# A change to a kernel

A Trainium2 kernel in raw Bass. Each change is traced through the code before it is run; then its result is given, and at the end why.

## The inputs

From the reference program:

~~~python
D_MODEL = 1024
BATCH = 1
SEQ = 512
DEPTH = 2
RET_HEADS = 4
RET_DK = 64
RET_DV = 128
RET_THETA = 10000.0
ATT_HEADS = 4
ATT_DIM = 64
ROPE_THETA = 500000.0
ROPE_DIMS = ATT_DIM // 4
DILATED_BRANCHES = ((128, 1), (512, 4), (2048, 16))
ATT_BLOCK = 128
MLSTM_HEADS = 4
MLSTM_DIM = 64
CONV_WIDTH = 4
CHUNK = 128
MIX_WIDTH = RET_HEADS * RET_DV + ATT_HEADS * ATT_DIM + MLSTM_HEADS * MLSTM_DIM
IN_SPLITS = (RET_HEADS * RET_DK, RET_HEADS * RET_DK, RET_HEADS * RET_DV, RET_HEADS * RET_DV,
             ATT_HEADS * ATT_DIM, ATT_HEADS * ATT_DIM, ATT_HEADS * ATT_DIM,
             MLSTM_HEADS * MLSTM_DIM, MLSTM_HEADS * MLSTM_DIM, MLSTM_HEADS * MLSTM_DIM,
             MLSTM_HEADS * MLSTM_DIM, MLSTM_HEADS, MLSTM_HEADS)
W_IN_COLS = sum(IN_SPLITS)
PEER_HEADS = 8
PEER_NKEYS = 128
PEER_EXPERTS = PEER_NKEYS * PEER_NKEYS
PEER_QDIM = 256
PEER_TOPK = 16
PEER_TOKEN_BLOCK = 128
PLE_DIM = 256
DN_ALPHA = (2 * DEPTH) ** 0.25
LN_EPS = 1e-5
def setup_inputs(seed: int = 0) -> dict:
    key = jax.random.key(seed)
    ks = jax.random.split(key, 24)
    nrm = lambda k, shape, s: jax.random.normal(k, shape, jnp.float32) * s
    mls_q = MLSTM_HEADS * MLSTM_DIM
    b_if = jnp.concatenate([
        nrm(ks[4], (DEPTH, MLSTM_HEADS), 0.1),
        jnp.broadcast_to(jnp.linspace(3.0, 6.0, MLSTM_HEADS), (DEPTH, MLSTM_HEADS)) + nrm(ks[5], (DEPTH, MLSTM_HEADS), 0.1),
    ], axis=-1)
    return {
        "x": nrm(ks[0], (BATCH, SEQ, D_MODEL), 1.0),
        "p": nrm(ks[1], (DEPTH, BATCH, SEQ, PLE_DIM), 1.0),
        "w_in": nrm(ks[2], (DEPTH, D_MODEL, W_IN_COLS), D_MODEL ** -0.5),
        "conv_w": nrm(ks[3], (DEPTH, CONV_WIDTH, 2 * mls_q), CONV_WIDTH ** -0.5),
        "b_if": b_if,
        "ret_norm_g": 1.0 + nrm(ks[6], (DEPTH, RET_HEADS * RET_DV), 0.02),
        "mlstm_norm_g": 1.0 + nrm(ks[7], (DEPTH, mls_q), 0.02),
        "w_out": nrm(ks[8], (DEPTH, MIX_WIDTH, D_MODEL), MIX_WIDTH ** -0.5 * DN_BETA),
        "ln1_g": 1.0 + nrm(ks[9], (DEPTH, D_MODEL), 0.02),
        "ln1_b": nrm(ks[10], (DEPTH, D_MODEL), 0.02),
        "peer_wq": nrm(ks[11], (DEPTH, D_MODEL, PEER_HEADS * PEER_QDIM), D_MODEL ** -0.5),
        "peer_keys": nrm(ks[12], (DEPTH, PEER_HEADS, 2, PEER_NKEYS, PEER_QDIM // 2), (PEER_QDIM // 2) ** -0.5),
        "peer_u": nrm(ks[13], (DEPTH, PEER_EXPERTS, D_MODEL), D_MODEL ** -0.5),
        "peer_v": nrm(ks[14], (DEPTH, PEER_EXPERTS, D_MODEL), DN_BETA),
        "ple_wg": nrm(ks[15], (DEPTH, D_MODEL, D_MODEL), D_MODEL ** -0.5),
        "ple_bg": nrm(ks[16], (DEPTH, D_MODEL), 0.02),
        "ple_wp": nrm(ks[17], (DEPTH, PLE_DIM, D_MODEL), PLE_DIM ** -0.5 * DN_BETA),
        "ln2_g": 1.0 + nrm(ks[18], (DEPTH, D_MODEL), 0.02),
        "ln2_b": nrm(ks[19], (DEPTH, D_MODEL), 0.02),
    }
def setup_inputs(seed=0):
    import zlib
    import numpy as np
    out = dict(_drawn_inputs(seed))
    spreads = {}
    factors = {'mlstm_norm_g': 3.024, 'ple_bg': 7.134, 'ret_norm_g': 2.677}
    for name, (base, spread) in spreads.items():
        noise = np.random.default_rng([zlib.crc32(name.encode()), seed]).standard_normal(out[name].shape)
        drawn = base * np.exp(spread * noise) if base else spread * noise
        out[name] = __import__('jax').numpy.asarray(drawn.astype(out[name].dtype))
    for name, factor in factors.items():
        out[name] = (out[name] * factor).astype(out[name].dtype)
    return out
~~~

## The kernel

This version passes the check below. Parts that the changes do not touch are left out, as marked.

~~~python
import math
from contextlib import ExitStack
import numpy as np
import concourse.bass as bass
from concourse import mybir
F32 = mybir.dt.float32
U32 = mybir.dt.uint32
ALU = mybir.AluOpType
ACT = mybir.ActivationFunctionType
AX_X = mybir.AxisListType.X
P = 128
DEPTH, SEQ, D = 2, 512, 1024
NB = SEQ // P
KT = D // P
H = 4
DK, DV = 64, 128
AD = 64
ROPE_HALF = AD // 4 // 2
GROUPS = {
    "ret_qk": (0, 512), "ret_v": (512, 512), "ret_g": (1024, 512), "att_qk": (1536, 512),
    "att_v": (2048, 256), "ml_qk": (2304, 512), "ml_vo": (2816, 512),
}
GATE_COL = 3328
W_ORDER = ["ret_qk", "ret_v", "att_qk", "att_v", "ml_qk", "ml_vo", "ret_g"]
PH, NKEYS, QD, TOPK = 8, 128, 256, 16
EXPERTS = NKEYS * NKEYS
PLE = 256
ALPHA = (2 * DEPTH) ** 0.25
EPS = 1e-5
NEG = -1e30
LOWEST = -3.0e38
TRI = [(NB - i) * P for i in range(NB)]
TRI_AT = [sum(TRI[:i]) for i in range(NB)]
STRIPS = sum(TRI)
ROWS_AT = [sum((i + 1) * P for i in range(j)) for j in range(NB)]
UR, VR, DR = 8, TOPK, 4
PC = D // NB
MIXER_STEPS = (
# ... lines 39 to 57 left out
BANKS_OF = {
# ... lines 59 to 63 left out
def bank_turns():
    used, turns = [0, 0], {}
    for step, i in MIXER_STEPS:
        ring, n = BANKS_OF.get(step, (0, 0))
        for j in range(n):
            turns[step, i, j] = (4 * ring + used[ring] % 4, used[ring] // 4 + 1)
            used[ring] += 1
    return turns
def tables():
    pos = np.arange(SEQ, dtype=np.float32)
    def rope(half, theta):
        inv = np.float32(theta) ** (-np.arange(half, dtype=np.float32) / np.float32(half))
        ang = pos[:, None] * inv[None, :]
        c, s = np.cos(ang), np.sin(ang)
        lay = lambda t: t.reshape(NB, P, 2 * half).transpose(1, 0, 2).reshape(P, -1)
        return lay(np.concatenate([c, c], 1)), lay(np.concatenate([-s, s], 1))
    row, col = np.arange(P)[:, None], np.arange(SEQ)[None, :]
    after = col - row
# ... lines 82 to 93 left out
    keep = f(np.eye(P), np.ones((P, P)), np.tile(np.arange(TOPK), (P, 1)))
# ... lines 95 to 97 left out
def build(nc, a, out):
    turns = bank_turns()
    keep_w, mixer_w = a["keep"].shape[1], a["mixer"].shape[1]
    with ExitStack() as ctx:
        def sb(name, shape, dt=F32):
            return ctx.enter_context(nc.sbuf_tensor(name, shape, dt))
        def sem(name):
            return ctx.enter_context(nc.semaphore(name))
        keep = sb("keep", [P, keep_w])
        ident, ones, iota16 = keep[:, 0:P], keep[:, P:2 * P], keep[:, 2 * P:2 * P + TOPK]
        x = sb("x", [P, NB, D])
        xT = sb("xT", [P, KT, SEQ])
        acc = sb("acc", [P, NB, D])
        ln = sb("ln", [P, 4, D])
# ... lines 112 to 114 left out
        gate_b = sb("gate_b", [H, 2])
        gate_w = sb("gate_w", [P, KT, 2 * H])
        stats = sb("stats", [P, 16, 6])
        lnst = sb("lnst", [P, 2, 6])
        mv = sb("mv", [P, 16, 2])
        rstd = sb("rstd", [P, 16])
        lnmv = sb("lnmv", [P, 2])
        lnr = sb("lnr", [P, 1])
        ARENA = 34816
        arena = sb("arena", [P, ARENA])
        at = [0]
        def take(n):
            at[0] += n
            assert at[0] <= ARENA, at[0]
            return arena[:, at[0] - n:at[0]]
        WB = KT * 512
# ... lines 131 to 133 left out
        def part(n):
            o[0] += n
            return mixt[:, o[0] - n:o[0]]
# ... lines 137 to 165 left out
        PADW = SEQ + 3
# ... lines 167 to 169 left out
        VLATE = 2 * WB // D
# ... lines 171 to 175 left out
        wq = take(KT * QD).rearrange("p (k c) -> p k c", k=KT)
# ... lines 177 to 179 left out
        pT = take(2 * SEQ).rearrange("p (k t) -> p k t", k=2)
        wp = take(2 * PC).rearrange("p (k c) -> p k c", k=2)
        bg = take(D)
# ... lines 183 to 204 left out
        bank = [ctx.enter_context(nc.psum_tensor(f"bank{n}", [P, 512], F32)) for n in range(8)]
# ... lines 206 to 213 left out
        ret_qkT_ready, ret_v_ready, att_qkT_ready, att_v_ready = (sem(n) for n in ("ret_qkT_ready", "ret_v_ready", "att_qkT_ready", "att_v_ready"))
        pad_filled, conv_done, ml_qkT_ready, ml_v_ready, ml_o_ready, ml_o_scaled = (sem(n) for n in ("pad_filled", "conv_done", "ml_qkT_ready", "ml_v_ready", "ml_o_ready", "ml_o_scaled"))
        gate_abs, gate_log, gates_ready, gate_cols_ready, gate_exp = (sem(n) for n in ("gate_abs", "gate_log", "gates_ready", "gate_cols_ready", "gate_exp"))
        ret_strip, ret_raw, var_ready, std_ready, ret_normed = (sem(n) for n in ("ret_strip", "ret_raw", "var_ready", "std_ready", "ret_normed"))
        att_masked, att_probs, att_probsT, att_done = (sem(n) for n in ("att_masked", "att_probs", "att_probsT", "att_done"))
        ml_expo, ml_weight, ml_strip, mix_ml = (sem(n) for n in ("ml_expo", "ml_weight", "ml_strip", "mix_ml"))
        ret_silu, mix_ret = sem("ret_silu"), sem("mix_ret")
        mixT_ready, x1_ready, x1T_ready = sem("mixT_ready"), sem("x1_ready"), sem("x1T_ready")
        acc_started = sem("acc_started")
        wq_in, keys_in, ple_in = sem("wq_in"), sem("keys_in"), sem("ple_in")
        q_full, q_ready, scored, chosen_rows, gexp_ready = (sem(n) for n in ("q_full", "q_ready", "scored", "chosen_rows", "gexp_ready"))
        u_free, v_free = sem("u_free"), sem("v_free")
        first_q_full, first_q_ready = sem("first_q_full"), sem("first_q_ready")
        gelu_done, wgt_ready, diag_ready, y_added = (sem(n) for n in ("gelu_done", "wgt_ready", "diag_ready", "y_added"))
        ple_full, ple_gate, ple_added = sem("ple_full"), sem("ple_gate"), sem("ple_added")
        held = sem("held")
        arrived = sem("arrived")
        u_in = [sem(f"u_in{n}") for n in range(UR)]
# ... lines 232 to 235 left out
        def number(s):
            return s.num if hasattr(s, "num") else int(s)
        layer_range = range(number(first), number(arrived) + 1)
        assert not any(number(s) in layer_range for s in (*u_in, *v_in, layer_done, passed, keep_in, x_in, out_done))
        flat = {n: a[n].rearrange("l r c -> (l r) c") for n in ("w_in", "w_out", "peer_wq", "ple_wg", "ple_wp", "pT")}
        def fill(e, step, i, n=0):
            b, turn = turns[step, i, n]
            if turn > 1:
                e.wait_ge(bank_free[b], turn - 1)
            return bank[b]
        def filled(step, i, n=0):
            return bank_full[turns[step, i, n][0]]
        def step_done(step, i, n=0):
            b, turn = turns[step, i, n]
            return bank_full[b], turn
        def read(e, step, i, n=0):
            b, turn = turns[step, i, n]
            e.wait_ge(bank_full[b], turn)
            return bank[b]
        def freed(step, i, n=0):
            return bank_free[turns[step, i, n][0]]
        def end_layer(e, layer, lead=False):
            e.sem_inc(arrived, 1)
            if lead:
                e.wait_ge(arrived, 5)
                e.sem_clear(layer_range)
                e.sem_inc(layer_done, 1)
            e.wait_ge(layer_done, layer + 1)
            e.sem_inc(passed, 1)
        def group_load(n):
            buf = wbuf[n % 2]
            if n < len(W_ORDER):
                c, w = GROUPS[W_ORDER[n]]
                return "w_in", c, w, 0, KT, buf[:, 0:KT * w].rearrange("p (k c) -> p k c", k=KT)
            half = n - len(W_ORDER)
            return "w_out", 0, D, half * KT // 2, KT // 2, buf.rearrange("p (k c) -> p k c", k=KT // 2)
        def weight(name):
            n = W_ORDER.index(name)
            w = GROUPS[name][1]
            return wbuf[n % 2][:, 0:KT * w].rearrange("p (k c) -> p k c", k=KT), w_in_sem[n % 2], 16 * (n // 2 + 1)
        def out_weight(half):
            n = len(W_ORDER) + half
            return wbuf[n % 2].rearrange("p (k c) -> p k c", k=KT // 2), w_in_sem[n % 2], 16 * (n // 2 + 1)
        block = ctx.enter_context(nc.Block())
        @block.sync
        def _(e):
            e.dma_start(keep[:, :], a["keep"]).then_inc(keep_in, 16)
            xr = a["x"].rearrange("(b p) d -> p b d", p=P)
            e.dma_start(x[:, :, :], xr).then_inc(x_in, 16)
            with e.Fori(0, DEPTH) as l:
                for n in range(len(W_ORDER) + 2):
                    name, c, w, k0, nk, dst = group_load(n)
                    if n >= 2:
                        b, turn = turns[W_ORDER[n - 2], NB - 1, 0]
                        e.wait_ge(bank_full[b], turn)
                    src = flat[name][bass.ds(l * D + k0 * P, nk * P), c:c + w]
                    e.dma_start(dst, src.rearrange("(k p) c -> p k c", p=P)).then_inc(w_in_sem[n % 2], 16)
                    if n == 1:
                        e.dma_start(mixt, a["mixer"]).then_inc(tables_in, 16)
                    if n == 3:
                        for n in range(4):
                            e.dma_start(ln[:, n, :], a["ln"].rearrange("l n d -> (l n) d")[bass.ds(l * 4 + n, 1), :].to_broadcast([P, D])).then_inc(params_in, 16)
                        e.dma_start(normg[:, :], a["norm_g"][bass.ds(l, 1), :].to_broadcast([P, H * DV + H * AD])).then_inc(params_in, 16)
                e.wait_ge(mix_ml, NB)
                e.wait_ge(mix_ret, NB)
                e.dma_start(wq, flat["peer_wq"][bass.ds(l * D, D), 0:QD].rearrange("(k p) c -> p k c", p=P)).then_inc(wq_in, 16)
                keys_at = a["keysT"].rearrange("l h c x n -> (l h c) (x n)")
                e.dma_start(keys.rearrange("p x n -> p (x n)"), keys_at[bass.ds(l * (PH * P), P), :]).then_inc(keys_in, 16)
                e.dma_start(pT, flat["pT"][bass.ds(l * PLE, PLE), :].rearrange("(k p) t -> p k t", p=P)).then_inc(ple_in, 16)
                e.dma_start(bg[0:1, :], a["ple_bg"][bass.ds(l, 1), :]).then_inc(ple_in, 16)
                wq_cols = flat["peer_wq"].rearrange("r (h c) -> h r c", h=PH)
                with e.Fori(0, PH - 1) as h:
                    e.wait_ge(q_full, h + 1)
                    e.dma_start(wq, wq_cols[bass.ds(h + 1, 1), bass.ds(l * D, D), :].rearrange("o (k p) c -> p (o k) c", p=P)).then_inc(wq_in, 16)
                    e.wait_ge(scored, h * NB + NB)
                    e.dma_start(keys.rearrange("p x n -> p (x n)"), keys_at[bass.ds((l * PH + h + 1) * P, P), :]).then_inc(keys_in, 16)
                for c in range(NB):
                    e.wait_ge(q_full, PH) if c == 0 else e.wait_ge(ple_full, c)
                    e.dma_start(wq, flat["ple_wg"][bass.ds(l * D, D), c * PC:(c + 1) * PC].rearrange("(k p) c -> p k c", p=P)).then_inc(ple_in, 16)
                    e.dma_start(wp, flat["ple_wp"][bass.ds(l * PLE, PLE), c * PC:(c + 1) * PC].rearrange("(k p) c -> p k c", p=P)).then_inc(ple_in, 16)
                end_layer(e, l)
            outr = out.rearrange("(b p) d -> p b d", p=P)
            e.dma_start(outr, x[:, :, :]).then_inc(out_done, 16)
            e.wait_ge(out_done, 16)
        @block.gpsimd
        def _(e):
            with e.Fori(0, DEPTH) as l:
                for b in range(NB):
                    e.memset(ml_v[:, b, :, AD:AD + 1], 1.0).then_inc(vones_set, 1)
                for step, i in MIXER_STEPS:
                    if step == "ret_qk":
                        if i >= 2:
                            e.wait_ge(*step_done("ret_tr", i - 2))
                        e.wait_ge(rope_terms, i + 1)
                        e.tensor_tensor(rot[i % 2], rot[i % 2], rot_b[i % 2], ALU.add).then_inc(rot_rows, 1)
                    elif step == "ret_pv" and i == H - 1:
                        e.wait_ge(*step_done("ret_pv", i))
                        for n in range(4):
                            e.memset(pads[n][:, 0:3], 0.0).then_inc(pads_clear, 1)
                    elif step == "ml_vo":
                        e.wait_ge(params_in, 80)
                        e.wait_ge(ml_o_ready, i + 1)
                        e.tensor_tensor(ml_o[:, i, :], ml_o[:, i, :], normg[:, H * DV:], ALU.mult).then_inc(ml_o_scaled, 1)
                    elif step == "ret_g":
                        e.wait_ge(ret_silu, i + 1)
                        e.tensor_tensor(ret_gate[:, i, :], ret_gate[:, i, :], normg[:, 0:H * DV], ALU.mult)
                        e.drain()
                        e.wait_ge(ret_normed, 1)
                        e.tensor_tensor(acc[:, i, 0:H * DV], acc[:, i, 0:H * DV], ret_gate[:, i, :], ALU.mult).then_inc(mix_ret, 1)
                def gather(table, ring, landed, free, h, b, ks):
                    for k in ks:
                        e.wait_ge(free, h * (NB * TOPK) + (b * TOPK + k + 1))
                        e.sem_inc(held, 1)
                        s = k % len(ring)
                        e.indirect_dma_start(ring[s], None, table, bass.IndirectOffsetOnAxis(ap=rows[:, b, k:k + 1], axis=0)).then_inc(landed[s], 16)
                U = (a["peer_u"], urow, u_in, u_free)
                V = (a["peer_v"], vrow, v_in, v_free)
                def gathers(h, first_head=False):
                    for b in range(NB):
                        e.wait_ge(chosen_rows, h * NB + (b + 1))
                        if first_head and b == 0:
                            gather(*U, h, b, range(UR))
                            gather(*V, h, b, range(VR - VLATE))
                            gather(*U, h, b, range(UR, TOPK))
                            gather(*V, h, b, range(VR - VLATE, TOPK))
                        else:
                            gather(*U, h, b, range(TOPK))
                            gather(*V, h, b, range(TOPK))
                gathers(0, first_head=True)
                with e.Fori(1, PH) as h:
                    gathers(h)
                end_layer(e, l, lead=True)
        @block.scalar
        def _(e):
            e.wait_ge(keep_in, 16)
            with e.Fori(0, DEPTH) as l:
# ... lines 372 to 375 left out
                for step, i in MIXER_STEPS:
# ... lines 377 to 404 left out
                    elif step == "ret_pv":
                        src = read(e, step, i).rearrange("p (b c) -> p b c", b=NB)
                        e.copy(acc[:, :, i * DV:(i + 1) * DV], src).then_inc(freed(step, i), 1)
                        e.drain()
                        e.sem_inc(ret_raw, 1)
                    elif step == "ret_norm":
                        e.wait_ge(var_ready, 1)
                        e.sqrt(rstd[:, :], rstd[:, :]).then_inc(std_ready, 1)
                    elif step == "gate_cols":
                        e.wait_ge(gate_cols_ready, 1)
                        e.activation(gcols[:, 1, :, :], gcols[:, 1, :, :], ACT.Exp, scale=-1.0).then_inc(gate_exp, 1)
# ... lines 416 to 442 left out
                        e.activation(ret_gate[:, i, :], read(e, step, i)[:, :], ACT.Silu).then_inc(freed(step, i), 1)
                        e.drain()
                        e.sem_inc(ret_silu, 1)
                    elif step == "ml_norm":
                        e.wait_ge(var_ready, 2)
                        e.sqrt(rstd[:, :], rstd[:, :]).then_inc(std_ready, 1)
                    elif step == "mix_tr" :
                        src = read(e, step, i, 1).rearrange("p (k t) -> p k t", k=4)
                        e.copy(xT[:, 4:8, i * P:(i + 1) * P], src).then_inc(freed(step, i, 1), 1)
                        e.drain()
                        e.sem_inc(mixT_ready, 1)
                    elif step == "out":
                        e.wait_ge(var_ready, 3 + i)
                        e.sqrt(lnr[:, :], lnr[:, :]).then_inc(std_ready, 1)
                    elif step == "x1_tr":
                        for n in range(2):
                            src = read(e, step, i, n).rearrange("p (k t) -> p k t", k=4)
                            e.copy(xT[:, 4 * n:4 * n + 4, i * P:(i + 1) * P], src).then_inc(freed(step, i, n), 1)
                        e.drain()
                        e.sem_inc(x1T_ready, 1)
# ... lines 463 to 466 left out
                def queries():
                    for n in range(2):
                        e.copy(qT[:, n, :], bank[4 + n][:, :])
                    e.drain()
                    e.sem_inc(q_ready, 1)
                def choice(b):
                    e.activation(gexp[:, b, :], gexp[:, b, :], ACT.Exp, bias=neg_best[:, b:b + 1], accum_out=gsum[:, b:b + 1]).then_inc(gexp_ready, 1)
# ... lines 474 to 478 left out
                def head(h, more):
                    for b in range(NB):
                        n = h * NB + b
                        e.wait_ge(u_free, n * TOPK + (UR + TOPK))
                        e.activation(act_d, dots[:, b % 2, :], ACT.Gelu).then_inc(gelu_done, 1)
                        if more or b == 0:
                            e.wait_ge(chosen_rows, n + NB)
                            choice((b + NB - 1) % NB)
                        if b == 0 and more:
                            e.wait_ge(q_full, h + 2)
                            queries()
                        if not more:
                            e.wait_ge(ple_full, b + 1)
                            if b > 0:
                                e.wait_ge(ple_added, b)
                            for m in range(2):
                                ins = e.activation(ple_s[:, m * 512:(m + 1) * 512], bank[4 + m][:, :], ACT.Sigmoid)
                            ins.then_inc(ple_gate, 1)
                        e.wait_ge(wgt_ready, n + 1)
                        for k in range(TOPK):
                            e.wait_ge(v_free, n * TOPK + (VR + k - DR + 1))
                            e.activation(diag[:, k % DR, :], ident, ACT.Copy, scale=wgt[:, b % 2, k:k + 1]).then_inc(diag_ready, 1)
                with e.Fori(0, PH - 1) as h:
                    head(h, True)
                head(PH - 1, False)
                for b in range(NB):
                    e.wait_ge(var_ready, 2 + NB + b + 1)
                    e.sqrt(lnr[:, :], lnr[:, :]).then_inc(std_ready, 1)
                end_layer(e, l)
        @block.vector
        def _(e):
            e.wait_ge(keep_in, 16)
            def head_norm(at_col, width, kind):
                for h in range(H):
                    for b in range(NB):
                        e.bn_stats(stats[:, h * NB + b, :], acc[:, b, at_col + h * width:at_col + (h + 1) * width])
                e.drain()
                for n in range(H * NB):
                    e.bn_aggr(mv[:, n, :], stats[:, n, :])
                e.drain()
                e.tensor_scalar(rstd[:, :], mv[:, :, 1], EPS, None, ALU.add).then_inc(var_ready, 1)
                e.wait_ge(std_ready, 1 + kind)
                e.reciprocal(rstd[:, :], rstd[:, :])
                e.drain()
                for h in range(H):
                    for b in range(NB):
                        n = h * NB + b
                        v = acc[:, b, at_col + h * width:at_col + (h + 1) * width]
                        e.tensor_scalar(v, v, mv[:, n, 0:1], rstd[:, n:n + 1], ALU.subtract, ALU.mult)
            def layer_norm(rows_, g, count, done):
                for n in range(2):
                    e.bn_stats(lnst[:, n, :], rows_[:, n * 512:(n + 1) * 512])
                e.drain()
                e.bn_aggr(lnmv[:, :], lnst[:, :, :].rearrange("p n c -> p (n c)"))
                e.drain()
                e.tensor_scalar(lnr[:, :], lnmv[:, 1:2], EPS, None, ALU.add).then_inc(var_ready, 1)
                e.wait_ge(std_ready, count)
                e.reciprocal(lnr[:, :], lnr[:, :])
                e.drain()
                e.tensor_scalar(rows_, rows_, lnmv[:, 0:1], lnr[:, 0:1], ALU.subtract, ALU.mult)
                e.drain()
                e.tensor_tensor(rows_, rows_, ln[:, g, :], ALU.mult)
                e.drain()
                return e.tensor_tensor(done, rows_, ln[:, g + 1, :], ALU.add)
            e.memset(layer_row[:, :], 0.0)
            e.drain()
            with e.Fori(0, DEPTH) as l:
# ... lines 546 to 593 left out
                def dot_products(h, b):
                    n = h * NB + b
                    for k in range(TOPK):
                        s = k % UR
                        e.wait_ge(u_in[s], (l * (PH * NB) + n) * (16 * TOPK // UR) + 16 * (k // UR + 1))
                        e.tensor_tensor_reduce(urow[s], urow[s], x[:, b, :], 1.0, 0.0, ALU.mult, ALU.add, dots[:, b % 2, k:k + 1]).then_inc(u_free, 1)
                    e.drain()
                for step, i in MIXER_STEPS:
# ... lines 602 to 668 left out
                        e.sem_inc(att_qkT_ready, 1)
                    elif step == "ret_norm":
                        e.wait_ge(ret_raw, H)
                        head_norm(0, DV, 0)
                        e.drain()
                        e.sem_inc(ret_normed, 1)
                    elif step == "gate_cols":
# ... lines 676 to 732 left out
                    elif step == "ml_pv":
# ... lines 734 to 744 left out
                        c = H * (DV + AD) + i * AD
                        e.tensor_tensor(acc[:, :, c:c + AD], src[:, :, 0:AD], mden.unsqueeze(2).to_broadcast([P, NB, AD]), ALU.mult).then_inc(freed(step, i), 1)
                        e.drain()
                    elif step == "ml_norm":
                        c = H * (DV + AD)
                        head_norm(c, AD, 1)
                        e.drain()
                        e.wait_ge(ml_o_scaled, NB)
                        for b in range(NB):
                            e.tensor_tensor(acc[:, b, c:], acc[:, b, c:], ml_o[:, b, :], ALU.mult).then_inc(mix_ml, 1)
                    elif step == "mix_tr":
                        src = read(e, step, i, 0).rearrange("p (k t) -> p k t", k=4)
# ... lines 757 to 759 left out
                    elif step == "out":
# ... lines 761 to 765 left out
                        for n in range(2):
                            v = x[:, i, n * 512:(n + 1) * 512]
                            e.scalar_tensor_tensor(v, v, ALPHA, read(e, step, i, n)[:, :], ALU.mult, ALU.add).then_inc(freed(step, i, n), 1)
                        e.drain()
                        layer_norm(x[:, i, :], 0, 3 + i, x[:, i, :]).then_inc(x1_ready, 1)
                        e.drain()
                    elif step == "first_q" and i < NB - 1:
                        if i == 0:
# ... lines 774 to 776 left out
                def add_y(n, b):
                    v = acc[:, b, :]
                    for m in range(2):
                        ins = e.tensor_tensor(v[:, m * 512:(m + 1) * 512], v[:, m * 512:(m + 1) * 512], bank[2 * (b % 2) + m][:, :], ALU.add)
                    ins.then_inc(y_added, 1)
                    e.drain()
                def head(h, more, add_first=True):
                    for b in range(NB):
                        n = h * NB + b
                        if b > 0 or add_first:
                            dot_products(h, b)
                        if more or b == 0:
                            c = (b + NB - 1) % NB
                            e.wait_ge(scored, h * NB + (NB if b == 0 else 2 * NB))
                            if b > 0 or add_first:
                                e.wait_ge(v_free, n * TOPK + VR)
                            e.sem_inc(held, 1)
                            choose(c)
                        e.wait_ge(gexp_ready, n + 1)
                        e.reciprocal(grec, gsum[:, b:b + 1])
                        e.drain()
                        e.wait_ge(gelu_done, n + 1)
                        e.scalar_tensor_tensor(wgt[:, b % 2, :], act_d, grec[:, 0:1], gexp[:, b, :], ALU.mult, ALU.mult).then_inc(wgt_ready, 1)
                        e.drain()
                        if b > 0 or add_first:
                            e.wait_ge(v_free, n * TOPK + VR)
                            add_y(n, (b + NB - 1) % NB)
                        if not more:
                            e.wait_ge(ple_gate, b + 1)
                            for m in range(2):
                                v = ple_s[:, m * 512:(m + 1) * 512]
                                e.tensor_tensor(v, v, bank[6 + m][:, :], ALU.mult)
                            e.drain()
                            v = acc[:, :, b * PC:(b + 1) * PC]
                            e.tensor_tensor(v, v, ple_s.rearrange("p (b c) -> p b c", b=NB), ALU.add).then_inc(ple_added, 1)
                            e.drain()
                e.wait_ge(acc_started, NB)
                head(0, True, add_first=False)
                with e.Fori(1, PH - 1) as h:
                    head(h, True)
                head(PH - 1, False)
                for b in range(NB):
                    if b == NB - 1:
                        e.wait_ge(v_free, PH * NB * TOPK + VR)
                        add_y(PH * NB, b)
                    layer_norm(acc[:, b, :], 2, 2 + NB + b + 1, x[:, b, :])
                    e.drain()
                e.tensor_scalar(layer_row[:, :], layer_row[:, :], float(EXPERTS), None, ALU.add)
                e.drain()
                end_layer(e, l)
        @block.tensor
        def _(e):
            e.wait_ge(keep_in, 16)
            e.wait_ge(x_in, 16)
            def project(step, i, w):
                wt, landed, count = weight(step)
                if i == 0:
                    e.wait_ge(landed, count)
                if (step, i) == ("ret_qk", 0):
                    e.wait_ge(xT_ready, KT)
                ps = fill(e, step, i)
                for k in range(KT):
                    ins = e.matmul(ps[:, 0:w], xT[:, k, i * P:(i + 1) * P], wt[:, k, :], start=(k == 0), stop=(k == KT - 1))
                ins.then_inc(filled(step, i), 1)
            def transposes(step, i, n, srcs):
                ps = fill(e, step, i, n)
                for m, src in enumerate(srcs):
                    ins = e.transpose(ps[:, m * P:(m + 1) * P], src, ident)
                ins.then_inc(filled(step, i, n), 1)
            def half(t, g, h, lo, hi):
                r = (h % 2) * 64
                return t[r:r + 64, g + h // 2, lo:hi]
            with e.Fori(0, DEPTH) as l:
                def query():
                    for n in range(2):
                        for k in range(KT):
                            ins = e.matmul(bank[4 + n][:, :], wq[:, k, n * P:(n + 1) * P], xT[:, k, :], start=(k == 0), stop=(k == KT - 1))
                    ins.then_inc(q_full, 1)
                def score(b):
                    for s in range(2):
                        c = (b // 2) * 256 + s * NKEYS
                        ins = e.matmul(bank[6 + b % 2][:, c:c + NKEYS], qT[:, s, b * P:(b + 1) * P], keys[:, s, :], start=True, stop=True)
                    ins.then_inc(scored, 1)
                for step, i in MIXER_STEPS:
# ... lines 861 to 965 left out
                    elif step == "first_q":
# ... lines 967 to 982 left out
                        if i >= 2:
                            e.wait_ge(chosen_rows, i - 1)
                        score(i)
                def head(h, more, first_head=False):
                    if more:
                        e.wait_ge(wq_in, h * 16 + 32)
                        if not first_head:
                            e.wait_ge(q_ready, h)
                        query()
                    for b in range(NB):
                        n = h * NB + b
                        if not more:
                            e.wait_ge(ple_in, 16 * (2 + 2 * (b + 1)))
                            if b == 0:
                                e.wait_ge(chosen_rows, PH * NB)
                            else:
                                e.wait_ge(ple_added, b)
                            for t in range(NB):
                                g = bank[4 + t // 2][:, (t % 2) * PC:(t % 2 + 1) * PC]
                                for k in range(KT):
                                    e.matmul(g, xT[:, k, t * P:(t + 1) * P], wq[:, k, :], start=(k == 0), stop=False)
                                e.matmul(g, ones[0:1, :], bg[0:1, b * PC:(b + 1) * PC], start=False, stop=True)
                                v = bank[6 + t // 2][:, (t % 2) * PC:(t % 2 + 1) * PC]
                                for k in range(2):
                                    ins = e.matmul(v, pT[:, k, t * P:(t + 1) * P], wp[:, k, :], start=(k == 0), stop=(k == 1))
                            ins.then_inc(ple_full, 1)
                        if not (first_head and b < 2):
                            e.wait_ge(y_added, h * NB + (b - 1)) if first_head or b > 0 else e.wait_ge(y_added, h * NB - 1)
                        for k in range(TOPK):
                            e.wait_ge(v_in[k], (l * (PH * NB) + n) * 16 + 16)
                            e.wait_ge(diag_ready, n * TOPK + (k + 1))
                            for m in range(2):
                                ins = e.matmul(bank[2 * (b % 2) + m][:, :], diag[:, k % DR, :], vrow[k][:, m * 512:(m + 1) * 512], start=(k == 0), stop=(k == TOPK - 1))
                            ins.then_inc(v_free, 1)
                        if b == 0 and more:
                            e.wait_ge(q_ready, h + 1)
                            e.wait_ge(keys_in, h * 16 + 32)
                            e.wait_ge(chosen_rows, h * NB + NB)
                            for c in range(NB):
                                score(c)
                head(0, True, first_head=True)
                with e.Fori(1, PH - 1) as h:
                    head(h, True)
                head(PH - 1, False)
                end_layer(e, l)
def kernel(**inputs):
    import concourse.bacc as _bacc
    from concourse.bass_utils import run_bass_kernel_spmd as _run
    i = {n: np.asarray(v) for n, v in inputs.items()}
    keep, mixer = tables()
    c = np.ascontiguousarray
    arrays = {
        "keep": keep,
        "mixer": mixer,
        "x": c(i["x"][0]),
        "pT": c(i["p"][:, 0].transpose(0, 2, 1)),
        "w_in": c(i["w_in"]),
        "conv_w": c(i["conv_w"].reshape(DEPTH, 4, 4, P).transpose(0, 3, 2, 1).reshape(DEPTH, P, 16)),
        "gate_b": c(i["b_if"].reshape(DEPTH, 2, H).transpose(0, 2, 1)),
        "norm_g": c(np.concatenate([i["ret_norm_g"], i["mlstm_norm_g"]], 1)),
        "w_out": c(i["w_out"]),
        "ln": c(np.stack([i["ln1_g"], i["ln1_b"], i["ln2_g"], i["ln2_b"]], 1)),
        "peer_wq": c(i["peer_wq"]),
        "keysT": c(i["peer_keys"].transpose(0, 1, 4, 2, 3)),
        "peer_u": c(i["peer_u"].reshape(DEPTH * EXPERTS, D)),
        "peer_v": c(i["peer_v"].reshape(DEPTH * EXPERTS, D)),
        "ple_wg": c(i["ple_wg"]),
        "ple_bg": c(i["ple_bg"]),
        "ple_wp": c(i["ple_wp"]),
    }
    nc = _bacc.Bacc("TRN2", target_bir_lowering=False, num_devices=1)
    aps = {n: nc.dram_tensor(f"in_{n}", v.shape, F32, kind="ExternalInput").ap() for n, v in arrays.items()}
    out = nc.dram_tensor("out", (SEQ, D), F32, kind="ExternalOutput").ap()
    build(nc, aps, out)
    r = _run(nc, [{f"in_{n}": v for n, v in arrays.items()}], core_ids=[0])
    return r.results[0]["out"].reshape(1, SEQ, D)
~~~

## The check

Each version is built for the chip and then run in the instruction-level simulator with its race detector on. The run must end, and the outputs must be finite and agree with the reference within bounds. A version can fail by a data race, a semaphore race, a deadlock, NaN or inf, wrong values, a read of memory that it has not written, or a refusal by the build. The simulator fills memory that was never written with NaN and refuses most reads of bytes that still belong to an earlier tile.

## Change 1, to the kernel above

~~~diff
--- before.py
+++ after.py
@@ -115,11 +115,8 @@
         gate_b = sb("gate_b", [H, 2])
         gate_w = sb("gate_w", [P, KT, 2 * H])
         stats = sb("stats", [P, 16, 6])
-        lnst = sb("lnst", [P, 2, 6])
         mv = sb("mv", [P, 16, 2])
         rstd = sb("rstd", [P, 16])
-        lnmv = sb("lnmv", [P, 2])
-        lnr = sb("lnr", [P, 1])
         ARENA = 34816
         arena = sb("arena", [P, ARENA])
         at = [0]
@@ -220,12 +217,14 @@
         ret_silu, mix_ret = sem("ret_silu"), sem("mix_ret")
         mixT_ready, x1_ready, x1T_ready = sem("mixT_ready"), sem("x1_ready"), sem("x1T_ready")
         acc_started = sem("acc_started")
-        wq_in, keys_in, ple_in = sem("wq_in"), sem("keys_in"), sem("ple_in")
+        wq_in, keys_in = sem("wq_in"), sem("keys_in")
+        pT_in, ple_wg_in, ple_wp_in = sem("pT_in"), sem("ple_wg_in"), sem("ple_wp_in")
         q_full, q_ready, scored, chosen_rows, gexp_ready = (sem(n) for n in ("q_full", "q_ready", "scored", "chosen_rows", "gexp_ready"))
         u_free, v_free = sem("u_free"), sem("v_free")
         first_q_full, first_q_ready = sem("first_q_full"), sem("first_q_ready")
         gelu_done, wgt_ready, diag_ready, y_added = (sem(n) for n in ("gelu_done", "wgt_ready", "diag_ready", "y_added"))
-        ple_full, ple_gate, ple_added = sem("ple_full"), sem("ple_gate"), sem("ple_added")
+        ple_gate_full, ple_value_full = sem("ple_gate_full"), sem("ple_value_full")
+        ple_gate, ple_added = sem("ple_gate"), sem("ple_added")
         held = sem("held")
         arrived = sem("arrived")
         u_in = [sem(f"u_in{n}") for n in range(UR)]
@@ -301,8 +300,8 @@
                 e.dma_start(wq, flat["peer_wq"][bass.ds(l * D, D), 0:QD].rearrange("(k p) c -> p k c", p=P)).then_inc(wq_in, 16)
                 keys_at = a["keysT"].rearrange("l h c x n -> (l h c) (x n)")
                 e.dma_start(keys.rearrange("p x n -> p (x n)"), keys_at[bass.ds(l * (PH * P), P), :]).then_inc(keys_in, 16)
-                e.dma_start(pT, flat["pT"][bass.ds(l * PLE, PLE), :].rearrange("(k p) t -> p k t", p=P)).then_inc(ple_in, 16)
-                e.dma_start(bg[0:1, :], a["ple_bg"][bass.ds(l, 1), :]).then_inc(ple_in, 16)
+                e.dma_start(pT, flat["pT"][bass.ds(l * PLE, PLE), :].rearrange("(k p) t -> p k t", p=P)).then_inc(pT_in, 16)
+                e.dma_start(bg[0:1, :], a["ple_bg"][bass.ds(l, 1), :]).then_inc(pT_in, 16)
                 wq_cols = flat["peer_wq"].rearrange("r (h c) -> h r c", h=PH)
                 with e.Fori(0, PH - 1) as h:
                     e.wait_ge(q_full, h + 1)
@@ -310,9 +309,11 @@
                     e.wait_ge(scored, h * NB + NB)
                     e.dma_start(keys.rearrange("p x n -> p (x n)"), keys_at[bass.ds((l * PH + h + 1) * P, P), :]).then_inc(keys_in, 16)
                 for c in range(NB):
-                    e.wait_ge(q_full, PH) if c == 0 else e.wait_ge(ple_full, c)
-                    e.dma_start(wq, flat["ple_wg"][bass.ds(l * D, D), c * PC:(c + 1) * PC].rearrange("(k p) c -> p k c", p=P)).then_inc(ple_in, 16)
-                    e.dma_start(wp, flat["ple_wp"][bass.ds(l * PLE, PLE), c * PC:(c + 1) * PC].rearrange("(k p) c -> p k c", p=P)).then_inc(ple_in, 16)
+                    e.wait_ge(q_full, PH) if c == 0 else e.wait_ge(ple_gate_full, c)
+                    e.dma_start(wq, flat["ple_wg"][bass.ds(l * D, D), c * PC:(c + 1) * PC].rearrange("(k p) c -> p k c", p=P)).then_inc(ple_wg_in, 16)
+                    if c > 0:
+                        e.wait_ge(ple_value_full, c)
+                    e.dma_start(wp, flat["ple_wp"][bass.ds(l * PLE, PLE), c * PC:(c + 1) * PC].rearrange("(k p) c -> p k c", p=P)).then_inc(ple_wp_in, 16)
                 end_layer(e, l)
             outr = out.rearrange("(b p) d -> p b d", p=P)
             e.dma_start(outr, x[:, :, :]).then_inc(out_done, 16)
@@ -446,14 +447,14 @@
                     elif step == "ml_norm":
                         e.wait_ge(var_ready, 2)
                         e.sqrt(rstd[:, :], rstd[:, :]).then_inc(std_ready, 1)
-                    elif step == "mix_tr" :
+                    elif step == "out":
+                        e.wait_ge(var_ready, 3 + i)
+                        e.sqrt(rstd[:, 0:1], rstd[:, 0:1]).then_inc(std_ready, 1)
+                    elif step == "mix_tr":
                         src = read(e, step, i, 1).rearrange("p (k t) -> p k t", k=4)
                         e.copy(xT[:, 4:8, i * P:(i + 1) * P], src).then_inc(freed(step, i, 1), 1)
                         e.drain()
                         e.sem_inc(mixT_ready, 1)
-                    elif step == "out":
-                        e.wait_ge(var_ready, 3 + i)
-                        e.sqrt(lnr[:, :], lnr[:, :]).then_inc(std_ready, 1)
                     elif step == "x1_tr":
                         for n in range(2):
                             src = read(e, step, i, n).rearrange("p (k t) -> p k t", k=4)
@@ -488,7 +489,7 @@
                             e.wait_ge(q_full, h + 2)
                             queries()
                         if not more:
-                            e.wait_ge(ple_full, b + 1)
+                            e.wait_ge(ple_gate_full, b + 1)
                             if b > 0:
                                 e.wait_ge(ple_added, b)
                             for m in range(2):
@@ -498,17 +499,19 @@
                         for k in range(TOPK):
                             e.wait_ge(v_free, n * TOPK + (VR + k - DR + 1))
                             e.activation(diag[:, k % DR, :], ident, ACT.Copy, scale=wgt[:, b % 2, k:k + 1]).then_inc(diag_ready, 1)
+                            if not more and b == NB - 1 and k == TOPK // 2:
+                                e.wait_ge(var_ready, 3 + NB)
+                                e.sqrt(rstd[:, 0:NB - 1], rstd[:, 0:NB - 1]).then_inc(std_ready, 1)
                 with e.Fori(0, PH - 1) as h:
                     head(h, True)
                 head(PH - 1, False)
-                for b in range(NB):
-                    e.wait_ge(var_ready, 2 + NB + b + 1)
-                    e.sqrt(lnr[:, :], lnr[:, :]).then_inc(std_ready, 1)
+                e.wait_ge(var_ready, 4 + NB)
+                e.sqrt(rstd[:, 0:1], rstd[:, 0:1]).then_inc(std_ready, 1)
                 end_layer(e, l)
         @block.vector
         def _(e):
             e.wait_ge(keep_in, 16)
-            def head_norm(at_col, width, kind):
+            def head_norm(at_col, width, count):
                 for h in range(H):
                     for b in range(NB):
                         e.bn_stats(stats[:, h * NB + b, :], acc[:, b, at_col + h * width:at_col + (h + 1) * width])
@@ -517,7 +520,7 @@
                     e.bn_aggr(mv[:, n, :], stats[:, n, :])
                 e.drain()
                 e.tensor_scalar(rstd[:, :], mv[:, :, 1], EPS, None, ALU.add).then_inc(var_ready, 1)
-                e.wait_ge(std_ready, 1 + kind)
+                e.wait_ge(std_ready, count)
                 e.reciprocal(rstd[:, :], rstd[:, :])
                 e.drain()
                 for h in range(H):
@@ -525,21 +528,24 @@
                         n = h * NB + b
                         v = acc[:, b, at_col + h * width:at_col + (h + 1) * width]
                         e.tensor_scalar(v, v, mv[:, n, 0:1], rstd[:, n:n + 1], ALU.subtract, ALU.mult)
-            def layer_norm(rows_, g, count, done):
-                for n in range(2):
-                    e.bn_stats(lnst[:, n, :], rows_[:, n * 512:(n + 1) * 512])
+            def layer_norm(src, g, count, dst):
+                w = len(src)
+                for m, rows_ in enumerate(src):
+                    for n in range(2):
+                        e.bn_stats(stats[:, 2 * m + n, :], rows_[:, n * 512:(n + 1) * 512])
                 e.drain()
-                e.bn_aggr(lnmv[:, :], lnst[:, :, :].rearrange("p n c -> p (n c)"))
+                for m in range(w):
+                    e.bn_aggr(mv[:, m, :], stats[:, 2 * m:2 * m + 2, :].rearrange("p n c -> p (n c)"))
                 e.drain()
-                e.tensor_scalar(lnr[:, :], lnmv[:, 1:2], EPS, None, ALU.add).then_inc(var_ready, 1)
+                e.tensor_scalar(rstd[:, 0:w], mv[:, 0:w, 1], EPS, None, ALU.add).then_inc(var_ready, 1)
+                for m, rows_ in enumerate(src):
+                    e.scalar_tensor_tensor(rows_, rows_, mv[:, m, 0:1], ln[:, g, :], ALU.subtract, ALU.mult)
                 e.wait_ge(std_ready, count)
-                e.reciprocal(lnr[:, :], lnr[:, :])
+                e.reciprocal(rstd[:, 0:w], rstd[:, 0:w])
                 e.drain()
-                e.tensor_scalar(rows_, rows_, lnmv[:, 0:1], lnr[:, 0:1], ALU.subtract, ALU.mult)
-                e.drain()
-                e.tensor_tensor(rows_, rows_, ln[:, g, :], ALU.mult)
-                e.drain()
-                return e.tensor_tensor(done, rows_, ln[:, g + 1, :], ALU.add)
+                for m, rows_ in enumerate(src):
+                    ins = e.scalar_tensor_tensor(dst[m], rows_, rstd[:, m:m + 1], ln[:, g + 1, :], ALU.mult, ALU.add)
+                return ins
             e.memset(layer_row[:, :], 0.0)
             e.drain()
             with e.Fori(0, DEPTH) as l:
@@ -669,7 +675,7 @@
                         e.sem_inc(att_qkT_ready, 1)
                     elif step == "ret_norm":
                         e.wait_ge(ret_raw, H)
-                        head_norm(0, DV, 0)
+                        head_norm(0, DV, 1)
                         e.drain()
                         e.sem_inc(ret_normed, 1)
                     elif step == "gate_cols":
@@ -747,7 +753,7 @@
                         e.drain()
                     elif step == "ml_norm":
                         c = H * (DV + AD)
-                        head_norm(c, AD, 1)
+                        head_norm(c, AD, 2)
                         e.drain()
                         e.wait_ge(ml_o_scaled, NB)
                         for b in range(NB):
@@ -767,7 +773,7 @@
                             v = x[:, i, n * 512:(n + 1) * 512]
                             e.scalar_tensor_tensor(v, v, ALPHA, read(e, step, i, n)[:, :], ALU.mult, ALU.add).then_inc(freed(step, i, n), 1)
                         e.drain()
-                        layer_norm(x[:, i, :], 0, 3 + i, x[:, i, :]).then_inc(x1_ready, 1)
+                        layer_norm([x[:, i, :]], 0, 3 + i, [x[:, i, :]]).then_inc(x1_ready, 1)
                         e.drain()
                     elif step == "first_q" and i < NB - 1:
                         if i == 0:
@@ -803,6 +809,7 @@
                             add_y(n, (b + NB - 1) % NB)
                         if not more:
                             e.wait_ge(ple_gate, b + 1)
+                            e.wait_ge(ple_value_full, b + 1)
                             for m in range(2):
                                 v = ple_s[:, m * 512:(m + 1) * 512]
                                 e.tensor_tensor(v, v, bank[6 + m][:, :], ALU.mult)
@@ -815,12 +822,11 @@
                 with e.Fori(1, PH - 1) as h:
                     head(h, True)
                 head(PH - 1, False)
-                for b in range(NB):
-                    if b == NB - 1:
-                        e.wait_ge(v_free, PH * NB * TOPK + VR)
-                        add_y(PH * NB, b)
-                    layer_norm(acc[:, b, :], 2, 2 + NB + b + 1, x[:, b, :])
-                    e.drain()
+                layer_norm([acc[:, b, :] for b in range(NB - 1)], 2, 3 + NB, [x[:, b, :] for b in range(NB - 1)])
+                e.wait_ge(v_free, PH * NB * TOPK + VR)
+                add_y(PH * NB, NB - 1)
+                layer_norm([acc[:, NB - 1, :]], 2, 4 + NB, [x[:, NB - 1, :]])
+                e.drain()
                 e.tensor_scalar(layer_row[:, :], layer_row[:, :], float(EXPERTS), None, ALU.add)
                 e.drain()
                 end_layer(e, l)
@@ -983,6 +989,29 @@
                         if i >= 2:
                             e.wait_ge(chosen_rows, i - 1)
                         score(i)
+                def embedding_gate(c):
+                    e.wait_ge(ple_wg_in, 16 * (c + 1))
+                    if c == 0:
+                        e.wait_ge(pT_in, 32)
+                    else:
+                        e.wait_ge(ple_gate, c)
+                    for t in range(NB):
+                        g = bank[4 + t // 2][:, (t % 2) * PC:(t % 2 + 1) * PC]
+                        for k in range(KT):
+                            e.matmul(g, xT[:, k, t * P:(t + 1) * P], wq[:, k, :], start=(k == 0), stop=False)
+                        ins = e.matmul(g, ones[0:1, :], bg[0:1, c * PC:(c + 1) * PC], start=False, stop=True)
+                    ins.then_inc(ple_gate_full, 1)
+                def embedding_value(c):
+                    e.wait_ge(ple_wp_in, 16 * (c + 1))
+                    if c == 0:
+                        e.wait_ge(chosen_rows, PH * NB)
+                    else:
+                        e.wait_ge(ple_added, c)
+                    for t in range(NB):
+                        v = bank[6 + t // 2][:, (t % 2) * PC:(t % 2 + 1) * PC]
+                        for k in range(2):
+                            ins = e.matmul(v, pT[:, k, t * P:(t + 1) * P], wp[:, k, :], start=(k == 0), stop=(k == 1))
+                    ins.then_inc(ple_value_full, 1)
                 def head(h, more, first_head=False):
                     if more:
                         e.wait_ge(wq_in, h * 16 + 32)
@@ -992,20 +1021,7 @@
                     for b in range(NB):
                         n = h * NB + b
                         if not more:
-                            e.wait_ge(ple_in, 16 * (2 + 2 * (b + 1)))
-                            if b == 0:
-                                e.wait_ge(chosen_rows, PH * NB)
-                            else:
-                                e.wait_ge(ple_added, b)
-                            for t in range(NB):
-                                g = bank[4 + t // 2][:, (t % 2) * PC:(t % 2 + 1) * PC]
-                                for k in range(KT):
-                                    e.matmul(g, xT[:, k, t * P:(t + 1) * P], wq[:, k, :], start=(k == 0), stop=False)
-                                e.matmul(g, ones[0:1, :], bg[0:1, b * PC:(b + 1) * PC], start=False, stop=True)
-                                v = bank[6 + t // 2][:, (t % 2) * PC:(t % 2 + 1) * PC]
-                                for k in range(2):
-                                    ins = e.matmul(v, pT[:, k, t * P:(t + 1) * P], wp[:, k, :], start=(k == 0), stop=(k == 1))
-                            ins.then_inc(ple_full, 1)
+                            embedding_value(b)
                         if not (first_head and b < 2):
                             e.wait_ge(y_added, h * NB + (b - 1)) if first_head or b > 0 else e.wait_ge(y_added, h * NB - 1)
                         for k in range(TOPK):
@@ -1014,6 +1030,8 @@
                             for m in range(2):
                                 ins = e.matmul(bank[2 * (b % 2) + m][:, :], diag[:, k % DR, :], vrow[k][:, m * 512:(m + 1) * 512], start=(k == 0), stop=(k == TOPK - 1))
                             ins.then_inc(v_free, 1)
+                        if not more and b < NB - 1:
+                            embedding_gate(b + 1)
                         if b == 0 and more:
                             e.wait_ge(q_ready, h + 1)
                             e.wait_ge(keys_in, h * 16 + 32)
@@ -1023,6 +1041,7 @@
                 head(0, True, first_head=True)
                 with e.Fori(1, PH - 1) as h:
                     head(h, True)
+                embedding_gate(0)
                 head(PH - 1, False)
                 end_layer(e, l)
 def kernel(**inputs):
~~~

### Trace

1. The hunks in order.
- Buffers: `lnst`, `lnmv`, `lnr` removed; SBUF shrinks.
- Semaphores: `ple_in` becomes `pT_in`, `ple_wg_in`, `ple_wp_in`; `ple_full` becomes `ple_gate_full`, `ple_value_full`.
- sync: pT and bg count on `pT_in`. The wq load waits `ple_gate_full`, the wp load `ple_value_full`.
- scalar: the `out` branch moves and takes the root of `rstd[:, 0:1]`; the sigmoid waits `ple_gate_full`. One sqrt of `rstd[:, 0:3]` sits in the last diag loop at k=8, and one of `rstd[:, 0:1]` after it.
- vector: `head_norm` takes a count. `layer_norm` takes lists, uses `stats`, `mv`, `rstd`, and fuses its arithmetic. It waits `ple_value_full`. The tail norms rows 0..2, then row 3.
- tensor: `embedding_gate` (banks 4, 5) and `embedding_value` (banks 6, 7) are split; gate 0 runs before head 7, gate b+1 after block b.

2. Semaphore placement. Net three more are created. All five new ones are created before `arrived = sem("arrived")`, so `layer_range = range(number(first), number(arrived) + 1)` should cover them; `first` is in left-out lines. The total is not printed, though the named ones are far below 256.

3. Counts of `var_ready`. `head_norm(0, DV, 1)` gives 1, `head_norm(c, AD, 2)` gives 2, and `out` gives 3..6 with i=0..3. The tail gives 7 and 8. Scalar waits `3 + i`, then `3 + NB` = 7, then `4 + NB` = 8. Vector waits `std_ready` at 1, 2, 3..6, 7, 8. Each engine alternates, so both agree. Reordering `elif` branches does not change the step order.

4. Arithmetic of `layer_norm`. The existing call `scalar_tensor_tensor(v, v, ALPHA, bank, mult, add)` shows the operand order. The first fused op is (row − mean)·g, the second (…)·rstd + b, with `ln[:, g + 1, :]`. That equals the old formula. The scalars `mv[:, m, 0:1]` and `rstd[:, m:m + 1]` are [P,1], as `grec[:, 0:1]` was. With w=3, `stats` slots 0..5 of 16 are used, `mv[:, 0:3, 1]` is [P,3], and `rstd[:, 0:3]` matches. With w=1 both are [P,1].

5. Same-engine hazards inside it. The Trainium skill's VectorE page says its pipeline flush does not make a read after write safe. bn_stats to bn_aggr has a drain; bn_aggr to the `rstd` write has a drain; the first fused op reads `mv` after that drain. The first fused op writes rows that the second reads: `e.drain()` after the reciprocal separates them, and it covers `rstd` too. The statistics read the rows before two drains, so the in-place overwrite is later.

6. Are `stats`, `mv`, `rstd` free when reused? Both `head_norm` calls are followed by `e.drain()`, and so is `layer_norm` in `out`. In the tail, the first call ends with undrained second ops reading `rstd[:, 0:3]`. Next comes `add_y(PH * NB, NB - 1)`, ending in `e.drain()`, before `stats`, `mv` and `rstd` are written again. The row 3 call is followed by a drain before `end_layer`.

7. Tail data. Row 0 gets its last y at n=29, row 1 at n=30, row 2 at n=31. The embedding column block b=3 is added to all rows before the tail and drained. So rows 0..2 are complete when normed. Row 3 waits `v_free` ≥ 512+16 = 528, then is added and normed. Overwriting x[:, 0:3] is preceded by the last dot products, on vector itself.

8. Gate banks 4 and 5, first trip. Could `embedding_gate(0)` overwrite a query that scalar still copies? In head 6, b=0, tensor waits `q_ready` ≥ 7. The copy for head 7 is made by scalar in head 6, followed by drain and `sem_inc(q_ready, 1)`, the seventh. Thus the read ended. Scores use `bank[6 + b % 2]` only, so the moved `chosen_rows` wait is not needed on 4 and 5, as far as the printed lines show; `choose` is left out.

9. Gate banks, later trips. Gate c waits `ple_gate` ≥ c, raised by the second sigmoid of block c−1. ScalarE is a strict FIFO by the Trainium skill's PSUM page, so the read of bank 4 is earlier as well. c=1: after PV of block 28, `ple_gate` ≥ 1. c=3: after PV of block 30, `ple_gate` ≥ 3. The halves of one bank are accumulated one after the other, each group finishing before the next start flag clears bits, so nothing is lost.

10. Value banks 6 and 7. c=0 waits `chosen_rows` ≥ 32, which the last choice raises. c>0 waits `ple_added` ≥ c, raised after vector's product with `bank[6 + m]` and a drain. Vector's read of those banks now needs the value matmuls: `e.wait_ge(ple_value_full, b + 1)` is there beside `ple_gate`.

11. `ple_s`. Its first write used to follow `chosen_rows` 32 through `ple_full`. Scalar itself waits `chosen_rows` ≥ n + NB = 28+4 = 32 at b=0 before the sigmoid, so that order survives. For b>0 `ple_added` ≥ b is explicit.

12. DMA buffers. wq chunk 0 waits `q_full` ≥ 8, chunk c `ple_gate_full` ≥ c. Matmuls complete in program order, so the final bias matmul's increment covers all reads of wq. wp chunk c>0 waits `ple_value_full` ≥ c; chunk 0 follows the `q_full` wait as before. Each of `ple_wg_in` and `ple_wp_in` has one load in flight: the next is issued only after a matmul that waited 16·(c+1). `pT_in` has two loads but its only wait is 32, the total. pT for the value matmuls rests on that same wait, earlier on tensor.

13. Deadlock at the new scalar wait. At n=31, k=8, scalar has issued diag 0..8, the last after `v_free` ≥ 496+13 = 509+8 = 517. Correction: the expression is 496 + 16 + 8 − 4 + 1 = 517 directly. Five matmul pairs of block 31 meet it. Then `var_ready` ≥ 7 needs vector through block 31: `v_free` ≥ 512 (block 30 done), `ple_gate` 4 (given before the diags), `ple_value_full` 4 (given before PV 31). Value 3 needs `ple_added` 3 and `ple_wp_in` 64; sync issues that after `ple_gate_full` 3 and `ple_value_full` 3. None needs diag 9..15. After the sqrt, scalar resumes, tensor finishes block 31, and vector gets 528.

14. Deadlock in earlier trips. Gate 0 needs `ple_wg_in` 16, from `q_full` 8, raised in head 6, whose last key load waits `scored` ≥ 28. Tensor has already passed that. Block 29: value 1 needs `ple_added` 1, from vector block 28, which needs gate 0 and value 0, both before PV 28. Vector's add at block 29 needs PV 28 only. No cycle.

15. Clear at layer end. The last waits consume `ple_gate_full` 4 (scalar), `ple_value_full` 4 (vector), `ple_wg_in` 64, `ple_wp_in` 64 and `pT_in` 32 (tensor), `std_ready` 8 and `var_ready` 8. Each comes before its engine's `arrived` increment, so no increment is left to land after the clear.

16. Weighing. No fault was found. The riskiest new access is gate 0's early write of banks 4 and 5, closed by `e.wait_ge(q_ready, h + 1)` in head 6. Next is the sqrt inside the diag loop, closed by step 13. The forecast is a pass; what doubt remains lies in left-out lines.

Verdict before the run: it passes the check (chance of passing: 93 in 100).

### Result

The version passed the check.

## Why change 1 passed

A near version was refused by the build:

~~~text
AssertionError: tensor_scalar on nc.gpsimd: op0=add and op1=pow must each be one of bypass, add, subtract, mult, max, min, is_equal, is_gt, is_ge, is_le, is_lt, the Pool engine's TENSOR_SCALAR op set (neuron-cc: NCC_IXCG966 "Instruction engine check failed (Pool)"; a bit-vector op pair is a Vector-engine-only form there, NCC_IBIR766). not_equal and the bit-vector ops run on nc.vector.tensor_scalar; divide, pow, mod and abs_max on neither engine's tensor_scalar
  line 1072, in kernel: build(nc, aps, out)
  line 324, in build: @block.gpsimd
  line 342, in _: head_rstd(1)
  line 328, in head_rstd: e.tensor_scalar(rstd[:, :], mv[:, :, 1], EPS, -0.5, ALU.add, ALU.pow).then_inc(rstd_ready, 1)
~~~

From that version to this one (the hunks that bear on the fault; 8 others are left out):

~~~diff
--- before.py
+++ after.py
@@ -324,10 +321,4 @@
         @block.gpsimd
         def _(e):
-            def head_rstd(count):
-                e.wait_ge(var_ready, count)
-                e.tensor_scalar(rstd[:, :], mv[:, :, 1], EPS, -0.5, ALU.add, ALU.pow).then_inc(rstd_ready, 1)
-            def row_rstd(count):
-                e.wait_ge(var_ready, count)
-                e.tensor_scalar(lnr[:, :], lnmv[:, 1:2], EPS, -0.5, ALU.add, ALU.pow).then_inc(rstd_ready, 1)
             with e.Fori(0, DEPTH) as l:
                 for b in range(NB):
@@ -339,10 +330,4 @@
                         e.wait_ge(rope_terms, i + 1)
                         e.tensor_tensor(rot[i % 2], rot[i % 2], rot_b[i % 2], ALU.add).then_inc(rot_rows, 1)
-                    elif step == "ret_norm":
-                        head_rstd(1)
-                    elif step == "ml_norm":
-                        head_rstd(2)
-                    elif step == "out" and i < NB - 1:
-                        row_rstd(3 + i)
                     elif step == "ret_pv" and i == H - 1:
                         e.wait_ge(*step_done("ret_pv", i))
@@ -427,4 +409,7 @@
                         e.drain()
                         e.sem_inc(ret_raw, 1)
+                    elif step == "ret_norm":
+                        e.wait_ge(var_ready, 1)
+                        e.sqrt(rstd[:, :], rstd[:, :]).then_inc(std_ready, 1)
                     elif step == "gate_cols":
                         e.wait_ge(gate_cols_ready, 1)
@@ -524,6 +520,7 @@
                     e.bn_aggr(mv[:, n, :], stats[:, n, :])
                 e.drain()
-                e.sem_inc(var_ready, 1)
-                e.wait_ge(rstd_ready, count)
+                e.tensor_scalar(rstd[:, :], mv[:, :, 1], EPS, None, ALU.add).then_inc(var_ready, 1)
+                e.wait_ge(std_ready, count)
+                e.reciprocal(rstd[:, :], rstd[:, :])
                 e.drain()
                 for h in range(H):
@@ -532,15 +529,22 @@
                         v = acc[:, b, at_col + h * width:at_col + (h + 1) * width]
                         e.tensor_scalar(v, v, mv[:, n, 0:1], rstd[:, n:n + 1], ALU.subtract, ALU.mult)
-            def layer_norm(rows_, g, count, done):
-                for n in range(2):
-                    e.bn_stats(lnst[:, n, :], rows_[:, n * 512:(n + 1) * 512])
+            def layer_norm(src, g, count, dst):
+                w = len(src)
+                for m, rows_ in enumerate(src):
+                    for n in range(2):
+                        e.bn_stats(stats[:, 2 * m + n, :], rows_[:, n * 512:(n + 1) * 512])
                 e.drain()
-                e.bn_aggr(lnmv[:, :], lnst[:, :, :].rearrange("p n c -> p (n c)"))
+                for m in range(w):
+                    e.bn_aggr(mv[:, m, :], stats[:, 2 * m:2 * m + 2, :].rearrange("p n c -> p (n c)"))
                 e.drain()
-                e.sem_inc(var_ready, 1)
-                e.scalar_tensor_tensor(rows_, rows_, lnmv[:, 0:1], ln[:, g, :], ALU.subtract, ALU.mult)
+                e.tensor_scalar(rstd[:, 0:w], mv[:, 0:w, 1], EPS, None, ALU.add).then_inc(var_ready, 1)
+                for m, rows_ in enumerate(src):
+                    e.scalar_tensor_tensor(rows_, rows_, mv[:, m, 0:1], ln[:, g, :], ALU.subtract, ALU.mult)
+                e.wait_ge(std_ready, count)
+                e.reciprocal(rstd[:, 0:w], rstd[:, 0:w])
                 e.drain()
-                e.wait_ge(rstd_ready, count)
-                return e.scalar_tensor_tensor(done, rows_, lnr[:, 0:1], ln[:, g + 1, :], ALU.mult, ALU.add)
+                for m, rows_ in enumerate(src):
+                    ins = e.scalar_tensor_tensor(dst[m], rows_, rstd[:, m:m + 1], ln[:, g + 1, :], ALU.mult, ALU.add)
+                return ins
             e.memset(layer_row[:, :], 0.0)
             e.drain()
~~~

The place most open to error is the reciprocal root. This version splits it across two engines: vector does `e.tensor_scalar(rstd[:, 0:w], mv[:, 0:w, 1], EPS, None, ALU.add)`, scalar does `e.sqrt(rstd[:, 0:1], rstd[:, 0:1])` (or the three-column form at k = 8), and vector then does `e.reciprocal(rstd[:, 0:w], rstd[:, 0:w])`. `var_ready` reaches 8 and `std_ready` matches it, with `e.drain()` after the reciprocal.

The near version did the job in one Pool instruction, `e.tensor_scalar(rstd[:, :], mv[:, :, 1], EPS, -0.5, ALU.add, ALU.pow)`. The build refused it in `head_rstd(1)`. The rule comes from the message: on nc.gpsimd each op of a tensor_scalar must be in the listed set, and pow is not, on either engine. Its `row_rstd` holds the same op pair and was not reached. In the passing version Pool computes no root, and the `tensor_scalar` calls printed in `head_norm` and `layer_norm` use add, subtract and mult.

The remaining new risk is scalar's wait inside the diag loop. At n = 31, k = 8 scalar has needed only `v_free` 517, while vector needs 512 to reach `var_ready` 7, so no cycle forms. Gate 0's early write of banks 4 and 5 is held by tensor's `e.wait_ge(q_ready, h + 1)` in head 6, which is 7.

The trace in hindsight. The forecast was right. Steps 8 and 13 decided it: the early gate write and the scalar wait inside the diag loop both recount correctly. Step 13 writes "496+13 = 509+8" and corrects it at once to 496 + 16 + 8 − 4 + 1 = 517. Step 4 checked shapes and operand order but not whether each op is allowed on its engine, which is where the near version failed. Step 2 rests on the left-out definition of `first`; step 8 on the left-out `choose`. Step 13 also takes the 16 starting increments of `v_free` from left-out lines. The simulator pass settles those doubts for the simulator only; the chip was not run.

To carry over. When a normalisation's reciprocal root moves between engines, check each ALU op against what the target engine's tensor_scalar accepts, then recount the handshake on both sides, including any wait placed inside another engine's loop.
